# A change to a kernel

A Trainium2 kernel in raw Bass. Each change is traced through the code before it is run; then its result is given, and at the end why.

## The inputs

From the reference program:

~~~python
D_MODEL = 1024
BATCH = 1
SEQ = 512
DEPTH = 2
D_MIX = D_MODEL
SSD_HEADS = 8
SSD_HEAD_DIM = 64
SSD_WIDTH = SSD_HEADS * SSD_HEAD_DIM
SSD_GROUPS = 2
SSD_STATE = 128
SSD_CONV = 4
SSD_CHUNK = 128
SSD_CONV_DIM = SSD_WIDTH + 2 * SSD_GROUPS * SSD_STATE
MLA_HEADS = 4
MLA_Q_LORA = 256
MLA_KV_LORA = 128
MLA_NOPE = 64
MLA_ROPE = 32
MLA_V = 64
MLA_QK = MLA_NOPE + MLA_ROPE
MLA_WIDTH = MLA_HEADS * MLA_V
ROPE_BASE = 10000.0
MOBA_HEADS = 4
MOBA_HEAD_DIM = 64
MOBA_WIDTH = MOBA_HEADS * MOBA_HEAD_DIM
MOBA_BLOCK = 256
MOBA_TOPK = 3
Q_BLOCK = 128
REL_BUCKETS = 32
REL_MAX_DIST = 128
N_EXPERTS = 16
N_EXPERT_GROUPS = 4
EXPERTS_PER_GROUP = N_EXPERTS // N_EXPERT_GROUPS
TOPK_GROUPS = 1
TOPK_EXPERTS = 2
D_EXPERT = 512
EPS = 1e-6
IN_SIZES = (SSD_WIDTH, SSD_CONV_DIM, SSD_HEADS, MLA_Q_LORA, MLA_KV_LORA, MLA_ROPE, MOBA_WIDTH, MOBA_WIDTH, MOBA_WIDTH)
N_IN = sum(IN_SIZES)
kernel_name = "hybrid_ssd_mla_moba_moe_block"
~~~

The reference program's inputs, by name, type and shape:

~~~text
x: float32 [1, 512, 1024]
c: float32 [1, 1024]
ada_w: float32 [2, 1024, 6144]
ada_b: float32 [2, 6144]
norm_mix_g: float32 [2, 1024]
norm_ffn_g: float32 [2, 1024]
w_in: float32 [2, 1024, 2728]
ssd_conv_w: float32 [2, 4, 1024]
ssd_conv_b: float32 [2, 1024]
ssd_dt_bias: float32 [2, 8]
ssd_a_log: float32 [2, 8]
ssd_d: float32 [2, 8]
ssd_norm_g: float32 [2, 512]
mla_q_norm_g: float32 [2, 256]
mla_w_uq: float32 [2, 256, 384]
mla_kv_norm_g: float32 [2, 128]
mla_w_ukv: float32 [2, 128, 512]
mla_q_gain: float32 [2, 96]
mla_k_gain: float32 [2, 96]
mla_out_g: float32 [2, 256]
moba_q_gain: float32 [2, 64]
moba_k_gain: float32 [2, 64]
moba_out_g: float32 [2, 256]
rel_bias: float32 [32, 4]
w_out: float32 [2, 1024, 1024]
router_w: float32 [1024, 16]
router_bias: float32 [16]
moe_w_gate: float32 [2, 16, 1024, 512]
moe_w_up: float32 [2, 16, 1024, 512]
moe_w_down: float32 [2, 16, 512, 1024]
~~~

## The kernel

This version passes the check below. Parts that the changes do not touch are left out, as marked.

~~~python
from contextlib import ExitStack
import numpy as np
import concourse.bass as bass
from concourse import mybir
F32 = mybir.dt.float32
F32R = mybir.dt.float32r
I32 = mybir.dt.int32
ACT = mybir.ActivationFunctionType
ALU = mybir.AluOpType
AX = mybir.AxisListType
P = 128
S, D, DEPTH = 512, 1024, 2
T = S // P
KD = D // P
NH, HP, NST = 8, 64, 128
NIN = 2728
MH, DQ, DN, DR, DV = 4, 96, 64, 32, 64
NE, DE = 16, 512
NOV = 7
NTL = NE + 1
# ... lines 21 to 24 left out
Z0, DT0, CQ0, CKV0, KR0, MQ0, MK0, MV0, NPROJ = 0, 512, 520, 776, 904, 936, 1192, 1448, 1704
C_ID, C_TRI, C_NEG, C_STR, C_ONE, C_MASK = 0, 128, 256, 384, 512, 640
# ... lines 27 to 42 left out
    half = DR // 2
# ... lines 44 to 69 left out
class Counted:
    def __init__(self, eng, sem):
        self.eng, self.sem, self.n = eng, sem, 0
    def __call__(self, ins):
# ... lines 74 to 80 stand in the diff
        address[name] = -(-nc.sbuf_base // 32) * 32
        return ctx.enter_context(nc.sbuf_tensor(name, shape, dt))
    sems = []
    def sem(name):
        sems.append(ctx.enter_context(nc.semaphore(name)))
        return sems[-1]
    x = sb("x", [P, T, D])
    mod = sb("mod", [P, 6 * D])
    gain = sb("gain", [P, D])
    actT = sb("actT", [P, KD, S])
    cst = sb("cst", [P, C_N])
    biasm = sb("biasm", [P, MH, S])
    rw = sb("rw", [P, KD, NE])
    rbias = sb("rbias", [P, NE])
    csil = sb("csil", [P, KD])
    prow = sb("prow", [64, P])
    pcol = sb("pcol", [P, 64])
    hpar = sb("hpar", [P, 3, NH])
# ... lines 99 to 103 left out
    ring = sb("ring", [P, 3, 4096])
# ... lines 105 to 108 left out
    def view(off, *dims, of=work):
        n = int(np.prod(dims))
        v = of[:, off:off + n]
        if len(dims) == 2:
            return v.rearrange("p (a b) -> p a b", a=dims[0])
        if len(dims) == 3:
            return v.rearrange("p (a b c) -> p a b c", a=dims[0], b=dims[1])
        return v
    proj = view(0, T, NPROJ)
# ... lines 118 to 120 left out
    s0 = 10944
# ... lines 122 to 137 left out
    sq = view(s0 + 1536, 1536)
    rtmp = view(s0 + 3584, 4, 320)
# ... lines 140 to 145 stand in the diff
    cqT = actT[:, 0:3, :]
    qrow = actT[:, 3:6, :].rearrange("p a b -> p (a b)").rearrange("p (t n) -> p t n", t=T)
    slots = [ring[:, n, :] for n in range(3)] + [view(4096 * n, 4096) for n in range(3)]
# ... lines 149 to 162 left out
    IN_ORDER = (1, 2, 3, 0, 4, 5)
# ... lines 164 to 171 left out
    u, au, ex, y1, r1, dt, dta = (sv(8 + 32 * k, 32) for k in range(7))
    eac, tend, cd, lny = (sv(264 + 32 * k, 32) for k in range(4))
    cums = sv(740, 64)
    acs, tot = cums[:, 0:32], cums[:, 32:64]
    ealog = sv(392, 8)
    ss_c, rs_c = sv(400, 8), sv(408, 8)
# ... lines 178 to 199 left out
    ps = [ctx.enter_context(nc.psum_tensor(f"ps{n}", [P, 512], F32)) for n in range(8)]
# ... lines 201 to 206 left out
    ones = cst[:, C_ONE:C_ONE + P]
    epsc = cst[:, C_EPS:C_EPS + 1]
    par = sem("small_params_loaded")
    gain_ld = sem("gain_loaded")
    next_ld = [sem(f"next_ada_block{b}_loaded") for b in range(4)]
# ... lines 212 to 217 stand in the diff
    slot_ld = [sem(f"slot{n}_loaded") for n in range(6)]
    vch = sem("vector_step")
# ... lines 220 to 226 stand in the diff
    pcol_sb = sem("params_in_columns")
    xss = sem("x_squares_summed")
    g_used = sem("gain_used")
# ... lines 230 to 237 left out
    silu_dn = sem("conv_silu_done")
    sp_u = sem("dt_abs_done")
    sp_e = sem("dt_exp_done")
    sp_y = sem("dt_one_plus_exp_done")
    sp_l = sem("dt_log_done")
# ... lines 243 to 247 left out
    c_ss = sem("latent_squares_summed")
# ... lines 249 to 272 left out
    qkv_ps = sem("mla_qkv_in_psum")
# ... lines 274 to 307 left out
    xt_ev = sem("expert_tokens_columns_out")
# ... lines 309 to 311 left out
    gu_ps = sem("gate_up_in_psum")
    sil = sem("gate_silu_done")
    hid_dn = sem("hidden_done")
# ... lines 315 to 333 left out
# ... lines 334 to 340 stand in the diff
            if b == 3:
                sp.wait_ge(next_ps, 1)
            src = A["ada_w"][bass.ds(layer, 1), :, 512 * b:512 * b + 512].rearrange("l (k p) n -> p (l k) n", p=P)
            sp.dma_start(slots[where[b]].rearrange("p (k n) -> p k n", k=KD), src).then_inc(next_ld[b], 16)
    def first_ada_bias(sp, layer):
        sp.dma_start(mod[:, 0:2 * D], A["ada_b"][bass.ds(layer, 1), 0:2 * D].broadcast_to([P, 2 * D])).then_inc(next_b, 16)
    def first_ada_sums(pe, where, banks):
        for b, bank in enumerate(banks):
            pe.wait_ge(next_ld[b], 16)
            w = slots[where[b]].rearrange("p (k n) -> p k n", k=KD)
            for k in range(KD):
                mm = pe.matmul(ps[bank][:, :], csil[:, k:k + 1].to_broadcast([P, P]), w[:, k, :],
                               start=k == 0, stop=k == KD - 1)
            mm.then_inc(next_ps, 1)
    def first_ada_out(v, banks):
        v.wait_ge(next_b, 16)
        for b, bank in enumerate(banks):
            v.wait_ge(next_ps, b + 1)
            m_ = mod[:, 512 * b:512 * b + 512]
            v.tensor_tensor(m_, ps[bank][:, :], m_, ALU.add).then_inc(next_ev, 1)
    bias_rows = view(1024, MH, 640)
    with nc.Block() as block:
# ... lines 363 to 398 left out
        def _(a):
            a.wait_ge(acc_ps, 1)
            a.activation(csil[:], ps[5][:, 0:KD], ACT.Silu).then_inc(ach, 1)
            for h in range(MH):
                a.wait_ge(acc_ps, h + 2)
                a.activation(bias_rows[:, h, 0:512], ps[h][:, :], ACT.Copy).then_inc(ach, 1)
# ... lines 405 to 446 stand in the diff
        def at_layer(ap, names="a n"):
            return ap[bass.ds(L, 1)]
# ... lines 449 to 474 stand in the diff
                        (A["mla_q_norm_g"][bass.ds(L, 1)].rearrange("l (f p) -> (l f) p", p=P), 40, 2, P),
                        (A["mla_kv_norm_g"][bass.ds(L, 1)].rearrange("l (f p) -> (l f) p", p=P), 42, 1, P),
                        (A["ssd_norm_g"][bass.ds(L, 1)].rearrange("l (f p) -> (l f) p", p=P), 43, 4, P),
                        (A["mla_out_g"][bass.ds(L, 1)].rearrange("l (f p) -> (l f) p", p=P), 47, 2, P),
                        (A["moba_out_g"][bass.ds(L, 1)].rearrange("l (f p) -> (l f) p", p=P), 49, 2, P),
# ... lines 480 to 505 stand in the diff
                def load_expert(n, j, number):
                    w, k = ((w_gate, KD), (w_up, KD), (w_down, 4))[j]
# ... lines 508 to 521 stand in the diff
# ... lines 522 to 525 left out
                    for j in range(2):
                        sp.wait_ge(gu_ps, 2 * (e - 2) + 1 + j)
                        load_expert(3 * (e % 2) + j, j, number)
                    if e >= 3:
                        sp.wait_ge(y_ps, 2 * (e - 3) + 2)
# ... lines 531 to 544 stand in the diff
                        sp.wait_ge(turn, i + 1)
                        eid = sp.value_load(ctl[0:1, bass.ds(i + 2, 1)], min_val=0, max_val=NE - 1)
                        for j, (w, k) in enumerate(((w_gate, KD), (w_up, KD), (w_down, 4))):
# ... lines 548 to 575 stand in the diff
# ... lines 576 to 590 left out
                for i, b in enumerate(IN_ORDER):
                    wd = in_width[b]
                    w_parts = [in_part(b, half) for half in range(2)]
                    for t in range(T):
                        n = group_no[("in", b, t)]
                        bank_free(n)
                        for k in range(KD):
# ... lines 598 to 601 left out
                            for m, (w_, h_) in enumerate(((hi, hl), (lo, hh), (hi, hh))):
                                first_, last_ = k == 0 and m == 0, k == KD - 1 and m == 2
                                if b in (1, 2):
                                    mm = pe.matmul(ps[n % 2][:, :], w_[:, P * t:P * t + P], h_, start=first_, stop=last_)
# ... lines 606 to 623 stand in the diff
                for c in range(T):
# ... lines 625 to 638 left out
                    for g in range(2):
                        if c > 0:
                            pe.wait_ge(seg_dn, 2 * (c - 1) + g + 1)
                        for h in range(4):
                            col = 8 * c + 4 * g + h
                            pe.matmul(ps[4 + g][:, P * h:P * h + P], ident, negt, start=True, stop=False)
                            mm = pe.matmul(ps[4 + g][:, P * h:P * h + P], dta[:, col:col + 1].to_broadcast([P, P]), tri,
# ... lines 646 to 652 stand in the diff
# ... lines 653 to 658 left out
                    if c > 0:
                        pe.wait_ge(h_dn, c)
                        pe.wait_ge(y_dn, c)
                        for g in range(2):
                            mm = pe.matmul(ps[7][:, 256 * g:256 * g + 256], xbcT[:, 6 + g, cs],
                                           hst[:, 256 * g:256 * g + 256], start=True, stop=True)
# ... lines 665 to 677 stand in the diff
# ... lines 678 to 717 left out
                def pv(n):
# ... lines 719 to 722 left out
                    for k in range(t + 1):
                        v = kv[:, k, 128 * h + DN:128 * h + DN + DV] if h < MH else \
                            proj[:, k, MV0 + HP * (h - MH):MV0 + HP * (h - MH) + HP]
                        mm = pe.matmul(ps[6 + h % 2][:, DV * t:DV * t + DV], pT[:, n % 2, P * k:P * k + P], v,
# ... lines 727 to 736 stand in the diff
# ... lines 737 to 744 left out
# ... lines 745 to 751 stand in the diff
# ... lines 752 to 779 left out
# ... lines 780 to 786 stand in the diff
                        pe.matmul(ps[5][:, NE * t:NE * t + NE], stri if tt == t else ones,
# ... lines 788 to 796 left out
# ... lines 797 to 803 stand in the diff
# ... lines 804 to 850 left out
                with pe.Fori(0, NOV - 1) as i:
                    with pe.If(nov > i + 1):
# ... lines 853 to 871 left out
                        for b in range(2):
                            for k in range(4):
# ... lines 874 to 883 stand in the diff
                def x_squares(after_w_out):
                    for t in range(T):
                        if after_w_out:
                            a.wait_ge(wo_ev, 2 * t + 2)
# ... lines 888 to 911 left out
                a.activation(pcol[:], ps[2][:, 0:64], ACT.Copy).then_inc(pcol_sb, 1)
# ... lines 913 to 915 left out
# ... lines 916 to 921 stand in the diff
                        n = group_no[("in", b, t)]
                        a.wait_ge(acc_ps, n + 1)
# ... lines 924 to 930 left out
                        a.activation(dst, ps[n % 2][:, 0:in_width[b]], ACT.Silu if b == 0 else ACT.Copy
                                     ).then_inc(win_ev, 1)
# ... lines 933 to 954 stand in the diff
                a.activation(eac, acs, ACT.Exp).then_inc(cume, 1)
# ... lines 956 to 961 stand in the diff
# ... lines 962 to 964 left out
                    a.activation(xs[:, c % 2, :], ps[2][:, :], ACT.Copy).then_inc(xs_cp, 1)
# ... lines 966 to 969 left out
                    a.activation(bmcb[:, c % 2, :], ps[3][:, :], ACT.Copy).then_inc(bm_cp, 1)
# ... lines 971 to 976 stand in the diff
                                     accum_out=ss_y[:, 2 * c + g:2 * c + g + 1]).then_inc(ysq, 1)
                for t in range(T):
                    a.wait_ge(qkv_ps, 2 * t + 1)
                    a.activation(qrow[:, t, :], ps[4 + t % 2][:, 0:384], ACT.Copy).then_inc(qkv_ev, 1)
# ... lines 981 to 1082 left out
                with a.Fori(0, NOV - 1) as i:
                    with a.If(nov > i + 1):
# ... lines 1085 to 1091 left out
                        a.activation(hT, ps[4][:, :].rearrange("p (k n) -> p k n", k=4), ACT.Copy).then_inc(ov_he, 1)
            @block.vector
            def _(v):
# ... lines 1095 to 1105 stand in the diff
                        n = 2 * t + b
                        v.wait_ge(acc_ps, group_no[("out", b, t)] + 1)
# ... lines 1108 to 1120 left out
                def in_weights_lo(i):
                    for half in range(2):
                        raw, lo, hi = in_part(IN_ORDER[i], half)
                        v.wait_ge(in_w_hi, 2 * i + half + 1)
                        v.tensor_tensor(lo, raw, hi.bitcast(F32), ALU.subtract).then_inc(in_w_lo, 1)
                def h_rows(base, shift, scale):
# ... lines 1127 to 1133 stand in the diff
                        if base:
# ... lines 1135 to 1147 left out
                in_weights_lo(1)
# ... lines 1149 to 1155 stand in the diff
                    y_ = yt[:, f % 2, :]
                    step(v.tensor_scalar(y_, xbcT[:, f, 3:3 + S], pcol[:, 24 + f:25 + f], pcol[:, 32 + f:33 + f],
                                         ALU.mult, ALU.add))
                    for k in (2, 1, 0):
                        ins = v.scalar_tensor_tensor(y_, xbcT[:, f, k:k + S], pcol[:, 8 * k + f:8 * k + f + 1], y_,
                                                     ALU.mult, ALU.add)
                        if k:
# ... lines 1163 to 1199 stand in the diff
                                    ).then_inc(c_ev, 1)
# ... lines 1201 to 1256 left out
                for c in range(T):
# ... lines 1258 to 1264 stand in the diff
                    step(v.tensor_reduce(ss_h[:, col:col + 16], s_.rearrange("p (a n) -> p a n", a=16), AX.X, ALU.add))
                v.wait_ge(y_dn, 4)
# ... lines 1267 to 1279 stand in the diff
                sq4 = sq[:, 0:T * DR].rearrange("p (t n) -> p t n", t=T)
                step(v.tensor_tensor(sq4, kr, kr, ALU.mult))
# ... lines 1282 to 1288 stand in the diff
                    raw, lo, hi = out_part(b, half)
# ... lines 1290 to 1336 left out
                for n in range(8 * T):
# ... lines 1338 to 1344 left out
                        head_out(h - 1)
# ... lines 1346 to 1352 stand in the diff
                                     bc(rs_y[:, 8:12].unsqueeze(2), T, 256), ALU.mult))
                v.tensor_tensor(proj[:, :, MQ0:MQ0 + 256], proj[:, :, MQ0:MQ0 + 256],
                                bc(rs_y[:, 12:16].unsqueeze(2), T, 256), ALU.mult).then_inc(yn, 1)
                for j in range(KD):
                    v.wait_ge(yc_hi, j + 1)
                    v.scalar_tensor_tensor(yL[:, j, :], ps[2 + j % 4][:, :], pcol[:, 43 + j:44 + j],
# ... lines 1359 to 1364 stand in the diff
# ... lines 1365 to 1400 left out
# ... lines 1401 to 1407 stand in the diff
# ... lines 1408 to 1493 left out
                for t in range(T):
                    v.wait_ge(cg[t], 32)
                    step(v.scalar_tensor_tensor(x[:, t, :], chosen[:, 2 * t, :], w12[:, 0, t:t + 1], x[:, t, :],
# ... lines 1497 to 1504 stand in the diff
                def rstd(dst, src, width, done):
# ... lines 1506 to 1510 left out
                g.wait_ge(h_ps, 2 * T)
# ... lines 1512 to 1520 stand in the diff
                        g.wait_ge(y_dn, c)
                    else:
                        g.wait_ge(h_ps, 2 * T)
# ... lines 1524 to 1529 stand in the diff
# ... lines 1530 to 1603 left out
def kernel(**inputs):
# ... lines 1605 to 1607 left out
    arrays, aps = {}, {}
# ... lines 1609 to 1611 left out
        aps[name] = nc.dram_tensor(f"in_{name}", a.shape, mybir.dt.from_np(a.dtype), kind="ExternalInput").ap()
    cpack, bucket_oh = shape_constants()
    arrays["shape_constants"], arrays["bucket_one_hot"] = cpack, bucket_oh
    cp = nc.dram_tensor("shape_constants", cpack.shape, F32, kind="ExternalInput").ap()
    bo = nc.dram_tensor("bucket_one_hot", bucket_oh.shape, F32, kind="ExternalInput").ap()
    out = nc.dram_tensor("out", (1, S, D), F32, kind="ExternalOutput").ap()
# ... lines 1618 to 1623 stand in the diff
~~~

## The check

Each version is built for the chip and then run in the instruction-level simulator with its race detector on. The run must end, and the outputs must be finite and agree with the reference within bounds. A version can fail by a data race, a semaphore race, a deadlock, NaN or inf, wrong values, a read of memory that it has not written, or a refusal by the build. The simulator fills memory that was never written with NaN and refuses most reads of bytes that still belong to an earlier tile.

## Change 1, to the kernel above

~~~diff
--- before.py
+++ after.py
@@ -74,7 +74,7 @@
         ins.then_inc(self.sem, 1)
         self.n += 1
         self.eng.wait_ge(self.sem, self.n)
-def trunk(nc, A, out, cpack, bucket_oh, relv, hf_rows, y_rows):
+def trunk(nc, A, out, cpack, bucket_oh, relv, hf_rows, y_rows, mod_rows):
     ctx = ExitStack()
     address = {}
     def sb(name, shape, dt=F32):
@@ -140,6 +140,11 @@
     hrow = view(18432, 2, D)
     zeros = view(18688, 512)
     hfrow = view(12288, T, D)
+    ada_half = [ring[:, 0, 2048 * j:2048 * j + 2048].rearrange("p (k n) -> p k n", k=4) for j in range(2)]
+    ada_acc = [gain[:, 512 * j:512 * j + 512] for j in range(2)]
+    yt_sq = view(s0 + 6144, 512)
+    def ada_bias_row(m):
+        return biasm[32 * (m % 4):32 * (m % 4) + 1, m // 4, :]
     def h_row(base, t):
         return hfrow[:, t, :] if base else hrow[:, t % 2, :]
     ws = view(16384, 2, 512)
@@ -212,6 +217,12 @@
     next_b = sem("next_ada_bias_loaded")
     next_ps = sem("next_ada_in_psum")
     next_ev = sem("next_ada_block_out")
+    ada_ld = [sem(f"ada_half{j}_loaded") for j in range(2)]
+    ada_b_ld = sem("ada_bias_rows_loaded")
+    ada_sm = sem("ada_products_added")
+    ada_ps = sem("ada_row_in_psum")
+    ada_row = sem("ada_row_out")
+    row_st = [sem(f"ada_rows_stored{j}") for j in range(3)]
     modb_ld = sem("mod_bias_loaded")
     bias_ld = sem("attention_bias_loaded")
     zero_wr = sem("further_rows_zeroed")
@@ -220,7 +231,6 @@
     ach = sem("scalar_step")
     gch = sem("gpsimd_step")
     acc_ps = sem("acc_in_psum")
-    ada_ev = sem("ada_block_out")
     win_ev = sem("w_in_block_out")
     wo_ev = sem("w_out_block_out")
     pcol_ps = sem("params_transposed")
@@ -334,7 +344,7 @@
     cdn = sem("token_tile_combined")
     first, last = sems[0].num, sems[-1].num
     assert last - first == len(sems) - 1
-    ADA_AT_START, ADA_AT_END = (0, 1, 2, 0), (3, 0, 1, 3)
+    ADA_AT_START = (0, 1, 2, 0)
     FURTHER = (4, 5, 2)
     def first_ada(sp, layer, where, b0, b1):
         for b in range(b0, b1):
@@ -405,42 +415,40 @@
             a.activation(bias_rows[:, :, 512:640], ps[4][:, :].rearrange("p (h n) -> p h n", h=MH), ACT.Copy
                          ).then_inc(ach, 1)
     nc.all_engine_barrier(sems_to_clear=range(first, last + 1))
-    mixer_loads = [("in", b) for b in IN_ORDER] \
-        + [("ada", 4), ("ada", 5), ("mla", 0)] + [("ada", b) for b in range(6, 11)] \
-        + [("out", 0), ("out", 1), ("ada", 11)]
-    NML = len(mixer_loads)
-    last_load = [max(n for n in range(NML) if (n + 1) % 3 == j) for j in range(3)]
-    load_no = {what: n for n, what in enumerate(mixer_loads)}
+    RING = {("in", b): 1 + i % 2 for i, b in enumerate(IN_ORDER)}
+    RING.update({("mla", 0): 0, ("out", 0): 1, ("out", 1): 2})
+    NADA = 12
+    ADA_AFTER = {5: 0, 7: 1, 10: 2, 11: 3, 13: 4, 14: 5, 17: 6, 18: 7, 21: 8}
+    ADA_ADDS = KD + 1
+    def ada_added(m, half):
+        return ada_sm, ADA_ADDS * m + (KD // 2) * (half + 1)
+    def ada_total_ready(m):
+        return ada_sm, ADA_ADDS * (m + 1)
+    def ada_block(m, layer):
+        return (layer, 4 + m) if m < 8 else ((layer + 1) % DEPTH, m - 8)
     in_width = [min(512, NIN - 512 * b) for b in range(6)]
-    groups = [("in", b, t) for b in IN_ORDER for t in range(T)] \
-        + [("ada", b, 0) for b in range(4, 11)] + [("out", b, t) for t in range(T) for b in range(2)] \
-        + [("ada", 11, 0)]
+    groups = [("in", b, t) for b in IN_ORDER for t in range(T)] + [("out", b, t) for t in range(T) for b in range(2)]
     group_no = {g: n for n, g in enumerate(groups)}
-    def slot_read(n):
-        what, b = mixer_loads[n]
-        if what == "mla":
-            return qkv_ps, 2 * T
+    def read_by_pe(what, b):
         return acc_ps, 1 + max(m for m, g in enumerate(groups) if g[:2] == (what, b))
     w_in_read = max(m for m, g in enumerate(groups) if g[0] == "in") + 1
     def in_part(b, half):
-        n, wd, i = (load_no[("in", b)] + 1) % 3, in_width[b], IN_ORDER.index(b)
+        n, wd, i = RING["in", b], in_width[b], IN_ORDER.index(b)
         cols = slice(4 * wd * half, 4 * wd * (half + 1))
         return slots[n][:, cols], slots_r[n][:, cols], in_hi[2 * (i % 2) + half][:, 0:4 * wd]
     def out_part(b, half):
-        n, cols = (load_no[("out", b)] + 1) % 3, slice(2048 * half, 2048 * (half + 1))
+        n, cols = RING["out", b], slice(2048 * half, 2048 * (half + 1))
         return slots[n][:, cols], slots_r[n][:, cols], out_hi[2 * b + half]
     def out_loaded(b):
-        n = load_no[("out", b)]
-        return slot_ld[(n + 1) % 3], 16 * (n // 3 + 1) + (16 if n % 3 == load_no[("mla", 0)] % 3 else 0)
+        return slot_ld[RING["out", b]], 16 * (len(IN_ORDER) // 2 + 1)
     def in_loaded(b):
-        n = load_no[("in", b)]
-        return slot_ld[(n + 1) % 3], 16 * (n // 3 + 1)
+        return slot_ld[RING["in", b]], 16 * (IN_ORDER.index(b) // 2 + 1)
     def out_before(n, kind):
         return sum(1 for g in groups[:n] if g[0] == kind)
     DQK = [DQ] * MH + [HP] * MH
     o_col = [CQ0 + DV * h for h in range(MH)] + [MQ0 + HP * h for h in range(MH)]
     y_col = [0, 128, 256, 384, CQ0, CQ0 + 128, MQ0, MQ0 + 128]
-    base_ld = [16 * (last_load[j] // 3 + 2) + (16 if (load_no[("mla", 0)] + 1) % 3 == j else 0) for j in range(3)]
+    base_ld = [32 + 16, 64 + 16, 64 + 16]
     def expert_loaded(e, odd, j):
         return slot_ld[3 * odd + j], 8 * (e + 1) if odd else 8 * e + base_ld[j]
     with nc.Fori(0, DEPTH) as L:
@@ -449,26 +457,36 @@
         with nc.Block() as block:
             @block.sync
             def _(sp):
-                def load(what, b, n):
-                    slot = slots[(n + 1) % 3]
-                    if n >= 3:
-                        sp.wait_ge(*slot_read(n - 3))
-                    if what == "ada":
-                        src = A["ada_w"][bass.ds(L, 1), :, 512 * b:512 * b + 512].rearrange("l (k p) n -> p (l k) n", p=P)
-                        dst = slot.rearrange("p (k n) -> p k n", k=KD)
-                    elif what == "in":
-                        w = in_width[b]
+                def load(what, b):
+                    slot, loaded = slots[RING[what, b]], slot_ld[RING[what, b]]
+                    if what == "in":
+                        i, w = IN_ORDER.index(b), in_width[b]
+                        if i >= 2:
+                            sp.wait_ge(*read_by_pe("in", IN_ORDER[i - 2]))
                         src = A["w_in"][bass.ds(L, 1), :, 512 * b:512 * b + w].rearrange("l (k p) n -> p (l k) n", p=P)
                         dst = slot[:, 0:KD * w].rearrange("p (k n) -> p k n", k=KD)
                     elif what == "out":
+                        sp.wait_ge(*read_by_pe("in", IN_ORDER[4 + b]))
                         src = A["w_out"][bass.ds(L, 1), :, 512 * b:512 * b + 512].rearrange("l (k p) n -> p (l k) n", p=P)
                         dst = slot.rearrange("p (k n) -> p k n", k=KD)
                     else:
+                        sp.wait_ge(*ada_added(NADA - 1, 1))
                         src = A["mla_w_uq"][bass.ds(L, 1)].rearrange("l (k p) n -> p (l k) n", p=P)
-                        sp.dma_start(slot[:, 0:768].rearrange("p (k n) -> p k n", k=2), src).then_inc(slot_ld[(n + 1) % 3], 16)
+                        sp.dma_start(slot[:, 0:768].rearrange("p (k n) -> p k n", k=2), src).then_inc(loaded, 16)
                         src = A["mla_w_ukv"][bass.ds(L, 1)].rearrange("l p n -> p (l n)")
                         dst = slot[:, 768:1280]
-                    sp.dma_start(dst, src).then_inc(slot_ld[(n + 1) % 3], 16)
+                    sp.dma_start(dst, src).then_inc(loaded, 16)
+                def load_ada(m):
+                    layer, b = ada_block(m, L)
+                    for half in range(2):
+                        if m:
+                            sp.wait_ge(*ada_added(m - 1, half))
+                        src = A["ada_w"][bass.ds(layer, 1), 512 * half:512 * half + 512, 512 * b:512 * b + 512]
+                        sp.dma_start(ada_half[half], src.rearrange("l (k p) n -> p (l k) n", p=P)).then_inc(ada_ld[half], 16)
+                def load_ada_bias(j):
+                    layer, b = ada_block(4 * j, L)
+                    src = A["ada_b"][bass.ds(layer, 1), 512 * b:512 * b + 2048].rearrange("l (r n) -> (l r) n", r=4)
+                    sp.dma_start(biasm[0:P:32, j, :], src).then_inc(ada_b_ld, 16)
                 sp.wait_ge(pads, 1)
                 rows = [(A["ssd_conv_w"][bass.ds(L, 1)].rearrange("l k (f p) -> (l k f) p", p=P), 0, 32, P),
                         (A["ssd_conv_b"][bass.ds(L, 1)].rearrange("l (f p) -> (l f) p", p=P), 32, 8, P),
@@ -480,26 +498,40 @@
                         (A["mla_q_gain"][bass.ds(L, 1)], 51, 1, DQ), (A["mla_k_gain"][bass.ds(L, 1)], 52, 1, DQ),
                         (A["moba_q_gain"][bass.ds(L, 1)], 53, 1, HP), (A["moba_k_gain"][bass.ds(L, 1)], 54, 1, HP)]
                 sp.dma_start(gain[:], A["norm_mix_g"][bass.ds(L, 1)].broadcast_to([P, D])).then_inc(gain_ld, 16)
-                load(*mixer_loads[0], 0)
+                load("in", IN_ORDER[0])
                 for src, r0, nr, w in rows:
                     sp.dma_start(prow[r0:r0 + nr, 0:w], src).then_inc(par, 16)
                 for n, name in enumerate(("ssd_dt_bias", "ssd_a_log", "ssd_d")):
                     sp.dma_start(hpar[:, n, :], A[name][bass.ds(L, 1)].broadcast_to([P, NH])).then_inc(par, 16)
-                load(*mixer_loads[1], 1)
-                load(*mixer_loads[2], 2)
-                for n, (what, b) in enumerate(mixer_loads):
-                    if n == load_no[("mla", 0)]:
-                        sp.wait_ge(acc_ps, w_in_read)
-                        sp.dma_start(mod[:, 2 * D:], A["ada_b"][bass.ds(L, 1), 2 * D:].broadcast_to([P, 4 * D])
-                                     ).then_inc(modb_ld, 16)
-                        src = bass.AP(tensor=relv.tensor, offset=relv.offset + P - 1,
-                                      ap=[[MH * 640 - 1, P], [640, MH], [1, S]])
-                        sp.dma_start(biasm[:], src).then_inc(bias_ld, 16)
-                    if n >= 3:
-                        load(what, b, n)
-                    if n == load_no[("mla", 0)]:
-                        sp.wait_ge(g_used, 1)
-                        sp.dma_start(gain[:], A["norm_ffn_g"][bass.ds(L, 1)].broadcast_to([P, D])).then_inc(gain_ld, 16)
+                load("in", IN_ORDER[1])
+                for j in range(3):
+                    load_ada_bias(j)
+                load_ada(0)
+                load("in", IN_ORDER[2])
+                load_ada(1)
+                load_ada(2)
+                load("in", IN_ORDER[3])
+                for m in (3, 4, 5):
+                    load_ada(m)
+                load("in", IN_ORDER[4])
+                for m in (6, 7, 8):
+                    load_ada(m)
+                load("in", IN_ORDER[5])
+                for m in (9, 10, 11):
+                    load_ada(m)
+                load("mla", 0)
+                load("out", 0)
+                load("out", 1)
+                sp.wait_ge(acc_ps, w_in_read)
+                sp.wait_ge(row_st[0], 16)
+                sp.wait_ge(row_st[1], 16)
+                sp.dma_start(mod[:, 2 * D:], mod_rows[bass.ds(L, 1), 2 * D:].broadcast_to([P, 4 * D])).then_inc(modb_ld, 16)
+                sp.wait_ge(ada_ps, NADA)
+                sp.dma_start(gain[:], A["norm_ffn_g"][bass.ds(L, 1)].broadcast_to([P, D])).then_inc(gain_ld, 16)
+                sp.wait_ge(row_st[2], 16)
+                src = bass.AP(tensor=relv.tensor, offset=relv.offset + P - 1,
+                              ap=[[MH * 640 - 1, P], [640, MH], [1, S]])
+                sp.dma_start(biasm[:], src).then_inc(bias_ld, 16)
                 w_gate = A["moe_w_gate"].rearrange("l e (k p) n -> (l e) p k n", p=P)
                 w_up = A["moe_w_up"].rearrange("l e (k p) n -> (l e) p k n", p=P)
                 w_down = A["moe_w_down"].rearrange("l e (k p) n -> (l e) p k n", p=P)
@@ -508,14 +540,15 @@
                     sp.dma_start(slots[n].rearrange("p (k n) -> p k n", k=k),
                                  w[bass.ds(L * NE + number, 1)].rearrange("o p k n -> p (o k) n")
                                  ).then_inc(slot_ld[n], 16)
-                for j in range(2):
-                    sp.wait_ge(*slot_read(last_load[j]))
-                    load_expert(j, j, 0)
+                sp.wait_ge(qkv_ps, 2 * T)
+                load_expert(0, 0, 0)
+                sp.wait_ge(*read_by_pe("out", 0))
+                load_expert(1, 1, 0)
                 sp.wait_ge(wo_ev, 8)
                 sp.wait_ge(xss, 2 * T)
                 for j in range(3):
                     load_expert(3 + j, j, 1)
-                sp.wait_ge(*slot_read(last_load[2]))
+                sp.wait_ge(*read_by_pe("out", 1))
                 load_expert(2, 2, 0)
                 for e in range(2, NTL):
                     if e == NE:
@@ -531,14 +564,8 @@
                         load_expert(3 * ((e - 1) % 2) + 2, 2, e - 1)
                 sp.wait_ge(y_ps, 2 * (NTL - 3) + 2)
                 load_expert(2, 2, number)
-                with sp.If(L < DEPTH - 1):
-                    sp.wait_ge(gu_ps, 2 * (NTL - 2) + 1)
-                    first_ada(sp, (L + 1) % DEPTH, ADA_AT_END, 0, 1)
-                    sp.wait_ge(gu_ps, 2 * (NTL - 1) + 1)
-                    first_ada(sp, (L + 1) % DEPTH, ADA_AT_END, 1, 2)
-                    sp.wait_ge(gu_ps, 2 * NTL)
-                    first_ada(sp, (L + 1) % DEPTH, ADA_AT_END, 2, 3)
-                    first_ada_bias(sp, (L + 1) % DEPTH)
+                sp.wait_ge(gu_ps, 2 * NTL)
+                sp.dma_start(mod[:, 0:2 * D], mod_rows[bass.ds(L + 1, 1), 0:2 * D].broadcast_to([P, 2 * D])).then_inc(next_b, 16)
                 nov = sp.value_load(ctl[0:1, 0:1], min_val=0, max_val=NOV)
                 with sp.Fori(0, NOV - 1) as i:
                     with sp.If(nov > i + 1):
@@ -548,28 +575,18 @@
                             sp.dma_start(slots[FURTHER[j]].rearrange("p (k n) -> p k n", k=k),
                                          w[bass.ds(L * NE + eid, 1)].rearrange("o p k n -> p (o k) n")
                                          ).then_inc(ov_w, 16)
-                with sp.If(L < DEPTH - 1):
-                    first_ada(sp, (L + 1) % DEPTH, ADA_AT_END, 3, 4)
+                sp.wait_ge(next_b, 16)
             @block.tensor
             def _(pe):
-                def slot_of(what, b):
-                    n = load_no[(what, b)]
-                    extra = 16 if n % 3 == load_no[("mla", 0)] % 3 and n >= load_no[("mla", 0)] else 0
-                    pe.wait_ge(slot_ld[(n + 1) % 3], 16 * (n // 3 + 1) + extra)
-                    return slots[(n + 1) % 3]
                 def bank_free(n):
                     if n >= 2:
                         kind = groups[n - 2][0]
-                        pe.wait_ge({"ada": ada_ev, "in": win_ev, "out": wo_ev}[kind], out_before(n - 1, kind))
-                def ada(b):
-                    n = group_no[("ada", b, 0)]
-                    w = slot_of("ada", b).rearrange("p (k n) -> p k n", k=KD)
-                    bank_free(n)
-                    for k in range(KD):
-                        mm = pe.matmul(ps[n % 2][:, :], csil[:, k:k + 1].to_broadcast([P, P]), w[:, k, :],
-                                       start=k == 0, stop=k == KD - 1)
-                        if k == KD - 1:
-                            mm.then_inc(acc_ps, 1)
+                        pe.wait_ge({"in": win_ev, "out": wo_ev}[kind], out_before(n - 1, kind))
+                def ada_total(m):
+                    pe.wait_ge(*ada_total_ready(m))
+                    if m >= 2:
+                        pe.wait_ge(ada_row, m - 1)
+                    pe.matmul(ps[6 + m % 2][:, :], ones, ada_acc[m % 2], start=True, stop=True).then_inc(ada_ps, 1)
                 def to_columns(base, behind=None):
                     for t in range(T):
                         pe.wait_ge(hrow_dn, base + t + 1)
@@ -606,18 +623,20 @@
                                 else:
                                     mm = pe.matmul(ps[n % 2][:, 0:wd], h_[:, P * t:P * t + P], w_, start=first_, stop=last_)
                         mm.then_inc(acc_ps, 1)
-                ada(4)
-                ada(5)
+                        if n in ADA_AFTER:
+                            ada_total(ADA_AFTER[n])
                 pe.wait_ge(pcol_sb, 1)
                 pe.wait_ge(dta_dn, 1)
                 pe.matmul(ps[2][:, 0:32], tri, dta, start=True, stop=True)
                 pe.matmul(ps[2][:, 32:64], ones, dta, start=True, stop=True).then_inc(cum_ps, 1)
+                ada_total(9)
                 pe.wait_ge(c_nm, 1)
                 for j in range(3):
                     for t in range(T):
                         tr = pe.transpose(ps[3 + j][:, P * t:P * t + P],
                                           proj[:, t, CQ0 + P * j:CQ0 + P * j + P], ident)
                     tr.then_inc(c_ps, 1)
+                ada_total(10)
                 pe.wait_ge(cume, 3)
                 pe.wait_ge(c_ev, 3)
                 pe.wait_ge(silu_dn, 8)
@@ -646,7 +665,8 @@
                                            start=False, stop=True)
                         mm.then_inc(dec_ps, 1)
                     if c == 0:
-                        pe.wait_ge(ada_ev, 2)
+                        ada_total(11)
+                        pe.wait_ge(win_ev, 24)
                     if c < T - 1:
                         pe.wait_ge(bm_cp, c + 1)
                         pe.wait_ge(xde_dn, c + 1)
@@ -665,13 +685,16 @@
                         mm.then_inc(yo_ps, 1)
                     pe.wait_ge(m_dn, 2 * c + 2)
                     pe.wait_ge(xde_dn, c + 1)
+                    if c == 0:
+                        pe.wait_ge(ada_row, NADA)
                     for g in range(2):
                         for h in range(4):
                             hh = 4 * g + h
                             mm = pe.matmul(ps[6][:, HP * hh:HP * hh + HP], mt[:, g, P * h:P * h + P],
                                            xdt[:, c % 2, HP * hh:HP * hh + HP], start=True, stop=True)
                     mm.then_inc(yd_ps, 1)
-                w = slot_of("mla", 0)
+                pe.wait_ge(slot_ld[RING["mla", 0]], 32)
+                w = slots[RING["mla", 0]]
                 wq = w[:, 0:768].rearrange("p (k n) -> p k n", k=2)
                 wkv = w[:, 768:1280]
                 pe.wait_ge(y_dn, 4)
@@ -727,10 +750,7 @@
                                        start=k == 0, stop=k == t)
                     mm.then_inc(pv_ps, 1)
                 pe.wait_ge(h_dn, 3)
-                for b in range(6, 10):
-                    ada(b)
                 pe.wait_ge(qkv_ev, 2 * T)
-                pe.wait_ge(ada_ev, 6)
                 turn_qk(0)
                 scores(0)
                 scores(1)
@@ -745,7 +765,6 @@
                 pv(8 * T - 1)
                 pe.wait_ge(q_sb, 8)
                 pe.wait_ge(k_sb, 8)
-                ada(10)
                 pe.wait_ge(yn, 1)
                 for j in range(KD):
                     if j >= 4:
@@ -780,7 +799,6 @@
                 for t in range(T):
                     tr = pe.transpose(ps[5][:, NE * t:NE * t + NE], rt_cols[:, P * t:P * t + P], cst[0:NE, C_ID:C_ID + NE])
                 tr.then_inc(rt_rows, 1)
-                ada(11)
                 pe.wait_ge(both_dn, 1)
                 for t in range(T):
                     for tt in range(t + 1):
@@ -797,7 +815,6 @@
                 for m in range(2 * T):
                     mm = pe.matmul(ps[3][:, 0:NT], row_oh[:, m, :], tile_tok[:, m, :], start=m == 0, stop=m == 2 * T - 1)
                 mm.then_inc(tab_ps, 1)
-                pe.wait_ge(ada_ev, 8)
                 pe.wait_ge(pos_dn, 2)
                 def turn_x(e, odd):
                     pe.wait_ge(gat[odd], 8 * (e + 1) if odd else 8 * (e + 2))
@@ -874,10 +891,6 @@
                                 mm = pe.matmul(ps[6 + b][:, :], hT[:, k, :], w[:, k, 512 * b:512 * b + 512],
                                                start=k == 0, stop=k == 3)
                         mm.then_inc(ov_yp, 1)
-                with pe.If(L < DEPTH - 1):
-                    pe.wait_ge(hid_dn, NTL)
-                    pe.wait_ge(xt_ev, 2 * NTL)
-                    first_ada_sums(pe, ADA_AT_END, (5, 0, 1, 2))
             @block.scalar
             def _(a):
                 step = Counted(a, ach)
@@ -916,6 +929,25 @@
                 def conv_silu(f):
                     a.wait_ge(conv_dn, f + 1)
                     a.activation(xbcT[:, f, 3:3 + S], yt[:, f % 2, :], ACT.Silu).then_inc(silu_dn, 1)
+                def ada_row_out(m):
+                    a.wait_ge(ada_ps, m + 1)
+                    p0 = 32 * (m % 4)
+                    a.activation(ada_bias_row(m), ps[6 + m % 2][p0:p0 + 1, :], ACT.Copy).then_inc(ada_row, 1)
+                def dt_exp():
+                    a.wait_ge(sp_u, 1)
+                    a.activation(ex, au, ACT.Exp, scale=-1.0).then_inc(sp_e, 1)
+                    a.wait_ge(par, 14 * 16)
+                    a.activation(ealog, hpar[:, 1, :], ACT.Exp).then_inc(sp_e, 1)
+                def latent_squares():
+                    a.wait_ge(win_ev, 12)
+                    a.wait_ge(silu_dn, 8)
+                    for t in range(T):
+                        if t:
+                            a.wait_ge(c_ss, 2 * t)
+                        a.activation(yt_sq[:, 0:256], proj[:, t, CQ0:CQ0 + 256], ACT.Square, accum_out=ss_c[:, t:t + 1]
+                                     ).then_inc(c_ss, 1)
+                        a.activation(yt_sq[:, 256:384], proj[:, t, CKV0:CKV0 + 128], ACT.Square,
+                                     accum_out=ss_c[:, 4 + t:5 + t]).then_inc(c_ss, 1)
                 m = 0
                 for i, b in enumerate(IN_ORDER):
                     for t in range(T):
@@ -933,22 +965,16 @@
                         if 1 <= m <= 8:
                             conv_silu(m - 1)
                         m += 1
+                        if n in ADA_AFTER:
+                            ada_row_out(ADA_AFTER[n])
+                        if n == 15:
+                            dt_exp()
+                            latent_squares()
+                        if n == 18:
+                            a.wait_ge(sp_y, 1)
+                            a.activation(lny, y1, ACT.Ln).then_inc(sp_l, 1)
                     if i + 2 < len(IN_ORDER):
                         in_weights_hi(i + 2)
-                a.wait_ge(sp_u, 1)
-                a.activation(ex, au, ACT.Exp, scale=-1.0).then_inc(sp_e, 1)
-                a.wait_ge(par, 14 * 16)
-                a.activation(ealog, hpar[:, 1, :], ACT.Exp).then_inc(sp_e, 1)
-                a.wait_ge(sp_y, 1)
-                a.activation(lny, y1, ACT.Ln).then_inc(sp_l, 1)
-                a.wait_ge(win_ev, 24)
-                for t in range(T):
-                    if t:
-                        a.wait_ge(c_ss, 2 * t)
-                    a.activation(sq[:, 0:256], proj[:, t, CQ0:CQ0 + 256], ACT.Square, accum_out=ss_c[:, t:t + 1]
-                                 ).then_inc(c_ss, 1)
-                    a.activation(sq[:, 256:384], proj[:, t, CKV0:CKV0 + 128], ACT.Square, accum_out=ss_c[:, 4 + t:5 + t]
-                                 ).then_inc(c_ss, 1)
                 a.wait_ge(cum_ps, 1)
                 a.activation(cums, ps[2][:, 0:64], ACT.Copy).then_inc(cum_sb, 1)
                 a.wait_ge(cum_sb, 1)
@@ -956,6 +982,8 @@
                 a.activation(cd, tot, ACT.Exp).then_inc(cume, 1)
                 a.wait_ge(tend_d, 1)
                 a.activation(tend, tend, ACT.Exp).then_inc(cume, 1)
+                ada_row_out(9)
+                ada_row_out(10)
                 a.wait_ge(c_ss, 2 * T)
                 for c in range(T):
                     a.wait_ge(xs_ps, c + 1)
@@ -971,6 +999,8 @@
                     for g in range(2):
                         a.wait_ge(seg_dn, 2 * c + g + 1)
                         a.activation(seg[:, g, :], seg[:, g, :], ACT.Exp).then_inc(seg_ex, 1)
+                    if c == 0:
+                        ada_row_out(11)
                     a.wait_ge(y_dn, c + 1)
                     for g in range(2):
                         a.activation(xde[:, c % 2, 256 * g:256 * g + 256], proj[:, c, 256 * g:256 * g + 256], ACT.Square,
@@ -1095,11 +1125,23 @@
                 step = Counted(v, vch)
                 def bc(ap, *shape):
                     return ap.to_broadcast([P, *shape])
-                def ada_out(b):
-                    n = group_no[("ada", b, 0)]
-                    v.wait_ge(acc_ps, n + 1)
-                    m_ = mod[:, 512 * b:512 * b + 512]
-                    v.tensor_tensor(m_, ps[n % 2][:, :], m_, ALU.add).then_inc(ada_ev, 1)
+                add = Counted(v, ada_sm)
+                def ada_sum(m):
+                    acc, p0 = ada_acc[m % 2], 32 * (m % 4)
+                    if m >= 2:
+                        v.wait_ge(ada_ps, m - 1)
+                    for k in range(KD):
+                        if k % 4 == 0:
+                            v.wait_ge(ada_ld[k // 4], 16 * (m + 1))
+                        w = ada_half[k // 4][:, k % 4, :]
+                        if k:
+                            add(v.scalar_tensor_tensor(acc, w, csil[:, k:k + 1], acc, ALU.mult, ALU.add))
+                        else:
+                            add(v.tensor_scalar(acc, w, csil[:, 0:1], None, ALU.mult))
+                    if m == 0:
+                        v.wait_ge(ada_b_ld, 48)
+                    v.tensor_tensor(acc[p0:p0 + 1, :], acc[p0:p0 + 1, :], ada_bias_row(m), ALU.add).then_inc(ada_sm, 1)
+                    add.n += 1
                 v.memset(prow[:], 0.0).then_inc(pads, 1)
                 def w_out_add(t):
                     for b in range(2 if t < T else 0):
@@ -1127,7 +1169,7 @@
                     g_ = mod[:, D * scale:D * scale + D]
                     v.wait_ge(gain_ld, 16 + (16 if base else 0))
                     if base:
-                        v.wait_ge(ada_ev, 7)
+                        v.wait_ge(modb_ld, 16)
                     v.scalar_tensor_tensor(g_, g_, 1.0, gain[:], ALU.add, ALU.mult).then_inc(g_used, 1)
                     v.wait_ge(g_used, 2 if base else 1)
                     for t in range(T):
@@ -1149,7 +1191,7 @@
                 v.wait_ge(pcol_sb, 1)
                 v.memset(xbcT[:, :, 0:3], 0.0).then_inc(pads, 1)
                 v.wait_ge(pads, 2)
-                for f in range(8):
+                def conv(f):
                     v.wait_ge(win_ev, f + 1)
                     if f >= 2:
                         v.wait_ge(silu_dn, f - 1)
@@ -1163,37 +1205,54 @@
                             step(ins)
                         else:
                             ins.then_inc(conv_dn, 1)
-                    if f % 4 == 3:
-                        in_weights_lo(2 + f // 4)
+                conv(0)
+                conv(1)
+                ada_sum(0)
+                conv(2)
+                conv(3)
+                conv(4)
+                ada_sum(1)
+                in_weights_lo(2)
+                conv(5)
+                conv(6)
+                conv(7)
+                ada_sum(2)
+                ada_sum(3)
+                in_weights_lo(3)
+                ada_sum(4)
+                ada_sum(5)
                 in_weights_lo(4)
-                in_weights_lo(5)
                 v.wait_ge(par, 14 * 16)
                 v.wait_ge(win_ev, 12)
                 u3 = u.rearrange("p (t h) -> p t h", t=T)
                 step(v.tensor_tensor(u3, proj[:, :, DT0:DT0 + NH], bc(hpar[:, 0:1, :], T, NH), ALU.add))
                 v.scalar_tensor_tensor(au, u, -1.0, u, ALU.mult, ALU.max).then_inc(sp_u, 1)
+                ada_sum(6)
+                ada_sum(7)
                 v.wait_ge(sp_e, 1)
                 v.tensor_scalar(y1, ex, 1.0, None, ALU.add).then_inc(sp_y, 1)
                 v.wait_ge(sp_y, 1)
                 step(v.scalar_tensor_tensor(r1, y1, -1.0, ex, ALU.add, ALU.subtract))
                 step(v.reciprocal(tend, y1))
                 step(v.tensor_tensor(r1, r1, tend, ALU.mult))
+                in_weights_lo(5)
+                ada_sum(8)
                 v.wait_ge(sp_l, 1)
                 step(v.tensor_tensor(lny, lny, r1, ALU.subtract))
                 step(v.scalar_tensor_tensor(dt, u, 0.0, lny, ALU.max, ALU.add))
                 v.wait_ge(sp_e, 2)
                 v.scalar_tensor_tensor(dta.rearrange("p (t h) -> p t h", t=T), dt.rearrange("p (t h) -> p t h", t=T),
                                        -1.0, bc(ealog.unsqueeze(1), T, NH), ALU.mult, ALU.mult).then_inc(dta_dn, 1)
-                v.wait_ge(modb_ld, 16)
-                ada_out(4)
-                ada_out(5)
                 v.wait_ge(crs, 2)
                 step(v.tensor_tensor(proj[:, :, CQ0:CQ0 + 256], proj[:, :, CQ0:CQ0 + 256],
                                      bc(rs_c[:, 0:4].unsqueeze(2), T, 256), ALU.mult))
                 v.tensor_tensor(proj[:, :, CKV0:CKV0 + 128], proj[:, :, CKV0:CKV0 + 128],
                                 bc(rs_c[:, 4:8].unsqueeze(2), T, 128), ALU.mult).then_inc(c_nm, 1)
+                ada_sum(9)
+                ada_sum(10)
                 v.wait_ge(cum_sb, 1)
                 v.tensor_tensor(tend, tot, acs, ALU.subtract).then_inc(tend_d, 1)
+                ada_sum(11)
                 for j in range(3):
                     v.wait_ge(c_ps, j + 1)
                     v.tensor_scalar(cqT[:, j, :], ps[3 + j][:, :], pcol[:, 40 + j:41 + j], None, ALU.mult
@@ -1258,7 +1317,6 @@
                     for g in range(2):
                         y_ = proj[:, c, 256 * g:256 * g + 256]
                         step(v.tensor_scalar(y_, y_, rs_y[:, 2 * c + g:2 * c + g + 1], None, ALU.mult))
-                ada_out(6)
                 def squares(src, width, col):
                     s_ = sq[:, 0:T * width]
                     step(v.tensor_tensor(s_.rearrange("p (t n) -> p t n", t=T), src, src, ALU.mult))
@@ -1267,13 +1325,11 @@
                 v.wait_ge(ysq, 8)
                 squares(proj[:, :, MQ0:MQ0 + 256], 256, 32)
                 squares(proj[:, :, MK0:MK0 + 256], 256, 48)
-                ada_out(7)
                 v.wait_ge(qkv_ev, 2 * T)
                 kno = kv.rearrange("p t (h n) -> p t h n", h=MH)[:, :, :, 0:DN]
                 sq3 = sq[:, 0:T * 256].rearrange("p (t h n) -> p t h n", t=T, h=MH)
                 step(v.tensor_tensor(sq3, kno, kno, ALU.mult))
                 step(v.tensor_reduce(ss_h[:, 16:32], sq[:, 0:T * 256].rearrange("p (a n) -> p a n", a=16), AX.X, ALU.add))
-                ada_out(8)
                 v.wait_ge(kr_dn, 1)
                 squares(qrow, 384, 0)
                 kr = proj[:, :, KR0:KR0 + DR]
@@ -1282,7 +1338,6 @@
                 step(v.tensor_reduce(ss_kr, sq4, AX.X, ALU.add))
                 ssk = ss_h[:, 16:32].rearrange("p (t h) -> p t h", t=T)
                 v.tensor_tensor(ssk, ssk, bc(ss_kr.unsqueeze(2), T, MH), ALU.add).then_inc(hss, 1)
-                ada_out(9)
                 v.wait_ge(hrs, 1)
                 def out_weights_lo(b, half):
                     v.wait_ge(out_w_hi, 2 * b + half + 1)
@@ -1346,7 +1401,6 @@
                     if n in (26, 30):
                         out_weights_lo(0, (n - 26) // 4)
                 head_out(7)
-                ada_out(10)
                 v.wait_ge(yrs, 2)
                 v.wait_ge(o_dn, 8)
                 step(v.tensor_tensor(proj[:, :, CQ0:CQ0 + 256], proj[:, :, CQ0:CQ0 + 256],
@@ -1359,6 +1413,7 @@
                                            actT_r[:, j, :].bitcast(F32), ALU.mult, ALU.subtract).then_inc(yc_ev, 1)
                 out_weights_lo(1, 0)
                 out_weights_lo(1, 1)
+                v.wait_ge(modb_ld, 16)
                 w_out_add(0)
                 h_rows(T, 3, 4)
                 def weights_lo(e, odd, parts):
@@ -1401,7 +1456,6 @@
                 step(v.scalar_tensor_tensor(mb, oh1, 100 * NEG, mb, ALU.mult, ALU.add))
                 first_max(oh2, mb, NE, C_REV16, eqw)
                 v.tensor_tensor(both, oh1, oh2, ALU.add).then_inc(both_dn, 1)
-                ada_out(11)
                 def of_choice(dst, src):
                     step(v.tensor_tensor(oh_v, oh12, bc(src.unsqueeze(1), 2, T * NE), ALU.mult))
                     return v.tensor_reduce(dst.rearrange("p a t -> p (a t)"),
@@ -1497,8 +1551,6 @@
                                                 ALU.mult, ALU.add))
                     v.scalar_tensor_tensor(x[:, t, :], chosen[:, 2 * t + 1, :], w12[:, 1, t:t + 1], x[:, t, :],
                                            ALU.mult, ALU.add).then_inc(cdn, 1)
-                with v.If(L < DEPTH - 1):
-                    first_ada_out(v, (5, 0, 1, 2))
             @block.gpsimd
             def _(g):
                 step = Counted(g, gch)
@@ -1512,9 +1564,16 @@
                 step(g.memset(zeros, 0.0))
                 y3_ = y_rows.rearrange("(p n) d -> p n d", n=NT)[:, NE:NT, :].rearrange("p n (b m) -> p (n b) m", b=2)
                 g.dma_start(y3_, zeros.unsqueeze(1).to_broadcast([P, 2 * (NT - NE), 512])).then_inc(zero_wr, 16)
+                def store_ada_rows(j):
+                    layer, b = (L, 4 + 4 * j) if j < 2 else (L + 1, 0)
+                    g.wait_ge(ada_row, 4 * (j + 1))
+                    dst = mod_rows[bass.ds(layer, 1), 512 * b:512 * b + 2048].rearrange("l (r n) -> (l r) n", r=4)
+                    g.dma_start(dst, biasm[0:P:32, j, :]).then_inc(row_st[j], 16)
+                store_ada_rows(0)
                 g.wait_ge(c_ss, 2 * T)
                 rstd(rs_c[:, 0:4], ss_c[:, 0:4], 256, crs)
                 rstd(rs_c[:, 4:8], ss_c[:, 4:8], 128, crs)
+                store_ada_rows(1)
                 for c in range(T):
                     g.wait_ge(xs_cp, c + 1)
                     if c > 0:
@@ -1524,6 +1583,7 @@
                         g.wait_ge(par, 14 * 16)
                     g.tensor_tensor(xd.rearrange("p (h n) -> p h n", h=NH), xs[:, c % 2, :].rearrange("p (h n) -> p h n", h=NH),
                                     hpar[:, 2, :].unsqueeze(2).to_broadcast([P, NH, HP]), ALU.mult).then_inc(xd_dn, 1)
+                store_ada_rows(2)
                 g.wait_ge(ysq, 8)
                 rstd(rs_y[:, 0:8], ss_y[:, 0:8], 256, yrs)
                 cos = cst[:, C_COS:C_COS + 64].rearrange("p (t n) -> p t n", t=T)
@@ -1618,6 +1678,7 @@
     relv = nc.dram_tensor("bias_by_distance", (P, MH, 640), F32, kind="Internal").ap()
     hf_rows = nc.dram_tensor("ffn_rows", (S, D), F32, kind="Internal").ap()
     y_rows = nc.dram_tensor("expert_rows", (P * NT, D), F32, kind="Internal").ap()
-    trunk(nc, aps, out, cp, bo, relv, hf_rows, y_rows)
+    mod_rows = nc.dram_tensor("modulation_rows", (DEPTH + 1, 6 * D), F32, kind="Internal").ap()
+    trunk(nc, aps, out, cp, bo, relv, hf_rows, y_rows, mod_rows)
     r = _run(nc, [arrays], core_ids=[0])
     return r.results[0]["out"]
~~~

### Trace

1. Hunks in order.
- `trunk` gains `mod_rows`, an Internal DRAM tensor (DEPTH+1, 6144).
- New views: `ada_half` (two 2048-column halves of `ring` slot 0), `ada_acc` (two 512-column halves of `gain`), `yt_sq` (work 17088..17600), `ada_bias_row(m)` (one `biasm` row at partition 0/32/64/96).
- New semaphores `ada_ld`, `ada_b_ld`, `ada_sm`, `ada_ps`, `ada_row`, `row_st`; `ada_ev` goes.
- `RING` gives slots 1 and 2 to `w_in`/`w_out` and slot 0 to ada halves, then mla. `groups` shrinks to 24 in plus 8 out.
- SP: new load order, `mod` read back from `mod_rows`, `biasm` loaded later, and the end-of-layer ada replaced by one DMA.
- PE: `ada_total(m)` into `ps[6 + m % 2]`; the ada matmuls go.
- ACT: `ada_row_out` is new; `dt_exp`, `latent_squares` and the Ln move into the in loop.
- Vector: `ada_sum` spread among other work. Gpsimd: `store_ada_rows`.

2. Mathematics. `ada_w` rows 512*half.. are split `(k p)`, so the half holds [128, 4, 512], and column k of `csil` matches row 128k+p. `acc[p, n]` sums eight products; the bias goes onto one partition p0; the `ones` matmul sums partitions. Every PSUM row then holds the full value. ACT copies row p0 to `biasm` row p0. Blocks m=0..7 are 4..11 of layer L, and m=8..11 are 0..3 of the next. Stores j=0,1,2 go to columns 2048, 4096 and row L+1 column 0. Row L+1 reaches 2, inside DEPTH+1 = 3. Values agree.

3. Operand rules. The bias add has both SBUF inputs starting at p0, the same quadrant. The ACT read is PSUM to SBUF in fp32. One matmul output is 512 fp32, one bank. The stores touch SBUF and DRAM only, with the partition step of 32 in dim 0. All legal by the rules the Trainium skill states on DMA partitions and PSUM.

4. `ada_sm` counts. `Counted` raises to 9m+1..9m+8, the bias add makes 9m+9, and `add.n += 1` follows. The first add of m+1 makes and awaits 9(m+1)+1, which includes that bias add. `ada_added(m, 0)` = 9m+4 and `ada_added(m, 1)` = 9m+8 are the last reads of each half. `ada_total_ready(m)` = 9(m+1). Each half has one load in flight, because load m waits on adds m-1, which waited `16 * m`. The three bias DMAs share `ada_b_ld`, but its only value is 48, the full total.

5. Can `ada_acc` or banks 6/7 be overwritten early? `ada_sum(m)` for m>=2 waits `ada_ps` m-1, so total m-2 has finished reading. `ada_total(m)` waits `ada_row` m-1, so row m-2 has left the bank. In the chunk loop bank 6 is first written after `pe.wait_ge(ada_row, NADA)`, and bank 7 at c>0 comes later in PE order. Banks agree.

6. `gain`: `g_used` is awaited in `h_rows(0, ..)` before `ada_sum(0)` writes it. The ffn reload waits `ada_ps` 12, past the last read. `h_rows(T)` waits `gain_ld` 32. Good.

7. Deadlock, first trips. SP issues ada 0 with no wait; `in2` waits `acc_ps` 4. Vector does conv 0, 1, `ada_sum(0)`, conv 2..4, `ada_sum(1)`, `in_weights_lo(2)`. ACT at n=3 does `conv_silu(2)` then hi(2), needing `in2`, which needs only group 3. At n=5 `ada_row_out(0)` needs total 0, whose sum precedes conv 2. Conv 5 needs `win_ev` 6 and `silu_dn` 4, both available by n=5.

8. Middle trips. hi(4) after n=11 needs `in4`, behind `load_ada(5)`, needing `ada_added(4, 1)`=44. `ada_sum(4)` needs `ada_ps` 3, total 2 after group 10, and lo(3) before it needs hi(3) after n=7. No circle. hi(5) after n=15 needs `in5`, behind `load_ada(8)`, needing `ada_sum(7)`; that needs `ada_ps` 6, total 5 after group 14, which needs `ada_row` 4, made at ACT n=11. None needs ACT past 15. `dt_exp` at n=15 needs `sp_u`, after lo(4), whose hi(4) is already past. At n=18 `sp_y` follows `ada_sum(7)` and `sp_e` 1.

9. Last trips. `ada_sum(8)` needs total 6 (group 17). `crs` needs gpsimd past `ada_row` 4 and `c_ss` 8. PE: cum, total 9, c_nm, transposes, total 10. Vector: c_nm, sums 9, 10, `tend_d`, sum 11 (needs `ada_ps` 10). ACT waits `tend_d`, then rows 9 and 10. Total 11 needs `ada_row` 10. Row 11 follows the seg exponentials, which need `dec_ps`, issued before total 11. It terminates.

10. Slot counts. Slot 0: mla 32, expert to 48 = `base_ld[0]`. Slots 1 and 2: three in loads and one out = 64, expert 80. `out_loaded` = 64. `out 0` waits `IN_ORDER[4]` and `out 1` waits `IN_ORDER[5]`, the last users of those slots. mla waits `ada_added(11, 1)`; expert 0 waits `qkv_ps` 8. These agree.

11. `biasm`: bias rows are read by the vector, written by ACT, stored by gpsimd after `ada_row` 4(j+1), and SP loads the attention bias only after all three `row_st`. Is anything else in `biasm` during the in stage? The old load sat behind `acc_ps >= w_in_read`, and the homes of `in_hi` are in left-out lines. The printed lines show no second user, so this stays a doubt.

12. `yt_sq`: written after `silu_dn` 8, and each t>0 waits `c_ss` 2t. `ws` at 16384..17408 overlaps by address. The definition of `yt` and the uses of `ws` are left out; the silu wait fits reuse of `yt`.

13. Removed waits. `ada_ev` 2 becomes `win_ev` 24 inside chunk 0, after its `dec_ps` matmuls. `ada_ev` 6 protected banks 0/1 from ada readers that no longer exist; `h_dn` 3 remains. `ada_ev` 7 becomes `modb_ld`, and the `mod` load waits `row_st[0]`, `row_st[1]` and `w_in_read`. Out groups now start at 24 rather than 31, flipping the parity of `n % 2`. The bank expressions of the out matmul and of `w_out_add` are in left-out lines, so a hard-coded parity cannot be excluded.

14. Layer end. `mod[:, 0:2D]` is loaded after `gu_ps` 2*NTL, and `row_st[2]` was awaited earlier on SP. `sp.wait_ge(next_b, 16)` closes it before SP leaves the block.

15. Weighing. No printed line yields a race, cycle or wrong count. The riskiest new access is the reuse of `gain` as accumulators and `biasm` as rows, closed by `sp.wait_ge(ada_ps, NADA)` and `sp.wait_ge(row_st[2], 16)`. The remaining doubts are unseen aliases of `biasm` and the out-bank parity. The forecast is a pass, with a data race as the main alternative.

Verdict before the run: it passes the check (chance of passing: 66 in 100).

### Result

The version passed the check. It also gave the right result on a Trainium2 chip.

## Why change 1 passed

A near version failed with a semaphore race:

~~~text
SemaphoreRace: DVE (I-4720) waits for semaphore $111 ada_bias_rows_loaded >= 16, which can be met by SP (I-264) (incremented it to 16) and also by SP (I-278) (incremented it to 48): on hardware the wait may pass after either.
~~~

From that version to this one:

~~~diff
--- before.py
+++ after.py
@@ -223,5 +223,5 @@
     ada_ps = sem("ada_row_in_psum")
     ada_row = sem("ada_row_out")
-    row_st = sem("ada_rows_stored")
+    row_st = [sem(f"ada_rows_stored{j}") for j in range(3)]
     modb_ld = sem("mod_bias_loaded")
     bias_ld = sem("attention_bias_loaded")
@@ -524,9 +524,10 @@
                 load("out", 1)
                 sp.wait_ge(acc_ps, w_in_read)
-                sp.wait_ge(row_st, 32)
+                sp.wait_ge(row_st[0], 16)
+                sp.wait_ge(row_st[1], 16)
                 sp.dma_start(mod[:, 2 * D:], mod_rows[bass.ds(L, 1), 2 * D:].broadcast_to([P, 4 * D])).then_inc(modb_ld, 16)
                 sp.wait_ge(ada_ps, NADA)
                 sp.dma_start(gain[:], A["norm_ffn_g"][bass.ds(L, 1)].broadcast_to([P, D])).then_inc(gain_ld, 16)
-                sp.wait_ge(row_st, 48)
+                sp.wait_ge(row_st[2], 16)
                 src = bass.AP(tensor=relv.tensor, offset=relv.offset + P - 1,
                               ap=[[MH * 640 - 1, P], [640, MH], [1, S]])
@@ -1138,6 +1139,6 @@
                         else:
                             add(v.tensor_scalar(acc, w, csil[:, 0:1], None, ALU.mult))
-                    if m % 4 == 0:
-                        v.wait_ge(ada_b_ld, 16 * (m // 4 + 1))
+                    if m == 0:
+                        v.wait_ge(ada_b_ld, 48)
                     v.tensor_tensor(acc[p0:p0 + 1, :], acc[p0:p0 + 1, :], ada_bias_row(m), ALU.add).then_inc(ada_sm, 1)
                     add.n += 1
@@ -1568,5 +1569,5 @@
                     g.wait_ge(ada_row, 4 * (j + 1))
                     dst = mod_rows[bass.ds(layer, 1), 512 * b:512 * b + 2048].rearrange("l (r n) -> (l r) n", r=4)
-                    g.dma_start(dst, biasm[0:P:32, j, :]).then_inc(row_st, 16)
+                    g.dma_start(dst, biasm[0:P:32, j, :]).then_inc(row_st[j], 16)
                 store_ada_rows(0)
                 g.wait_ge(c_ss, 2 * T)
~~~

The easiest place to break was completion counting on semaphores shared by several DMAs. `load_ada_bias` is issued three times in a row, each adding 16 to `ada_b_ld`, with no wait between. The printed version makes one wait, `v.wait_ge(ada_b_ld, 48)` at `m == 0`. 48 is the full total (3 x 16), so no partial mix of increments can meet it.

The near version waited for `16 * (m // 4 + 1)`. The message names the first of these: a wait for 16 on `ada_bias_rows_loaded`, which SP I-264 (to 16) and SP I-278 (to 48) can both meet.

The Trainium skill's DMA page gives the rule: engines finish independently, two in-flight DMAs sharing a semaphore can fill each other's count, and its advice is one semaphore per in-flight slot. By that page a four-row load likely runs on k = 4 engines at most, so the sequencer posts at least 12 at once. Three loads then give 36, past 16 before any row need have landed (not run).

The same kind of count stood in `row_st` at 32, two of its three stores; its other wait, 48, was the full total. The message does not name `row_st`. The passing version gives each store its own `row_st[j]`, awaited at 16.

The trace in hindsight. Step 4 decided it: "its only value is 48, the full total". Its counts 9m+4, 9m+8 and 9(m+1) recompute, as do step 8's 44 and step 13's 31 against 24. Step 15 put the main risk in the reuse of `gain` and `biasm`; the near run puts it in shared DMA counts. The trace did not say why `row_st` is split.

Step 13 omits the removed `pe.wait_ge(ada_ev, 8)`. Steps 5, 11, 12 and 13 rest partly on left-out lines: the bank of the chunk-state matmul, other users of `biasm`, `yt`, and the out-bank parity. The simulator pass settles these doubts for the checked run; the chip run adds only that its result was right.

To carry over. When a change puts several DMAs in flight on one semaphore, check that every wait on it asks for the full total of all issued, or that each increment the wait does not count is ordered after the wait or after the increments it counts, or that each DMA has its own semaphore.
